# Transformer block: two FFNs, paged differential attention, RWKV-style chunk recurrence

A Trainium2 kernel in raw Bass, and a series of changes to it. Each change is traced through the code, then its result is given.

Dense products run as numbered units. SyncE loads weight columns into `stg`, ScalarE and VectorE split them into a high and a low part, and TensorE sums three partial products into `dense[0]` or `dense[1]`, three PSUM banks each. ScalarE and VectorE evacuate those banks, and buffers of different phases share one SBUF arena. The recurrence runs `NC` = 16 chunks of 64 tokens, in which Pool builds block-diagonal operands, TensorE multiplies, and ScalarE and VectorE copy results out of PSUM, often one partition half each. All order between engines comes from the semaphores of `Events`, where `LINES` puts several events on one semaphore with a base count; VectorE also drains after every instruction through `in_turn`.

## The inputs

The reference program's inputs, by name, type and shape:

~~~text
x_prompt: float32 [1, 1024, 1024]
x_sample: float32 [8, 1, 1024]
cache_k: float32 [1, 160, 128, 8, 64]
cache_v: float32 [1, 160, 128, 4, 128]
state_wkv: float32 [1, 8, 8, 64, 64]
state_shift: float32 [1, 8, 1792]
page_table: int32 [8, 16]
ffn1_norm: float32 [1, 1024]
ffn1_up: float32 [1, 1024, 5632]
ffn1_down: float32 [1, 2816, 1024]
mix_norm: float32 [1, 1024]
w_in: float32 [1, 1024, 5376]
gate_bias: float32 [1, 2048]
rw_mu: float32 [1, 1792]
rw_w0: float32 [1, 512]
rw_w2: float32 [1, 64, 512]
rw_a0: float32 [1, 512]
rw_a2: float32 [1, 64, 512]
rw_g2: float32 [1, 128, 512]
rw_k_k: float32 [1, 512]
rw_k_a: float32 [1, 512]
rw_r_k: float32 [1, 8, 64]
rw_ln_w: float32 [1, 512]
rw_ln_b: float32 [1, 512]
da_lq1: float32 [1, 64]
da_lk1: float32 [1, 64]
da_lq2: float32 [1, 64]
da_lk2: float32 [1, 64]
da_subln: float32 [1, 512]
w_proj_a: float32 [1, 512, 1024]
w_proj_b: float32 [1, 512, 1024]
w_out: float32 [1, 1024, 1024]
ffn2_norm: float32 [1, 1024]
ffn2_up: float32 [1, 1024, 5632]
ffn2_down: float32 [1, 2816, 1024]
final_norm: float32 [1024]
~~~

## The kernel

This version passes the check below. Parts that the changes do not touch are left out, as marked.

~~~python
import concourse.bass as bass
from concourse import mybir
from concourse.alu_op_type import AluOpType as ALU
from contextlib import ExitStack
import math
import numpy as np
F32 = mybir.dt.float32
F32R = mybir.dt.float32r
I32 = mybir.dt.int32
ACT = mybir.ActivationFunctionType
AX = mybir.AxisListType.X
ds = bass.ds
P = 128
D = 1024
KT = D // P
NP = 1024
NS = 8
NT = NP + NS
NCH = 3
CH = NT // NCH
FT = 22
GROUP = 8
RW = 512
RW_COLS = 3 * RW + 256
ZT = RW_COLS // P
HP = 4
QT0, VT0, GT0 = ZT, ZT + 2 * HP, ZT + 3 * HP
GT = 2 * KT
C = 64
NC = NP // C
PAGES = 16
PAGE = 128
N_PHYS = 160
EPS = 1e-6
GN_EPS = 1e-5 * 64 * 64
LAM_INIT = 0.8 - 0.6 * math.exp(0.0)
SCALE = 64 ** -0.5
LOGDECAY = -math.exp(-0.5)
LEVELS = 5
PARAMS = [("ffn1_norm", 8), ("mix_norm", 8), ("ffn2_norm", 8), ("final_norm", 8), ("gate_bias", 16),
          ("rw_mu", ZT), ("rw_w0", 4), ("rw_a0", 4), ("rw_k_k", 4), ("rw_k_a", 4), ("rw_r_k", 4),
          ("rw_ln_w", 4), ("rw_ln_b", 4), ("da_subln", 4)]
ROW = {}
NROWS = 0
# ... lines 45 to 49 left out
CONST_COLS = [("ident", 128), ("ones", 128), ("block_ones", 128), ("top_ones", 128), ("bottom_ones", 128),
              ("causal", 128), ("ident_stack", 64), ("strict_st", 64), ("incl_st", 64),
              ("pair_ts", 64), ("pair_st", 64)] + [(f"level{l}", 64) for l in range(LEVELS)]
CONST_AT = {}
NCONST = 0
# ... lines 55 to 60 left out
    def put(name, a):
        table[:, CONST_AT[name]:CONST_AT[name] + a.shape[1]] = a
# ... lines 63 to 76 left out
        put(f"level{l}", ((s // (2 * half) == t // (2 * half)) & (s // half % 2 == 0) & (t // half % 2 == 1)) * 1.0)
    pos = np.concatenate([np.arange(NP), np.full(NS, PAGES * PAGE)]).astype(np.float32)
    inv = (np.float32(10000.0) ** (-np.arange(32, dtype=np.float32) / np.float32(32))).astype(np.float32)
    ang = (pos[None, :] * inv[r % 32][:, None]).astype(np.float32)
    sign = np.where(r % 64 < 32, 1.0, -1.0).astype(np.float32)[:, None]
    rot = np.stack([np.cos(ang), np.sin(ang) * sign], 1).astype(np.float32)
    fresh = np.broadcast_to((np.arange(NP) % C != 0).astype(np.float32), (P, NP)).copy()
    return table, rot, fresh
LINES = [
    [("x_moved1", 4), ("lam_exp", 1), ("k_tok_made", 9), ("probs_made", 64), ("q_bc", NS), ("s_exp", 2), ("o_sq", HP),
     ("z_act", 2), ("lora_act", 2 * HP), ("ck_p", 2 * NC), ("y_sq", HP), ("yb_high", HP), ("merge_high", KT), ("y_moved1", 4)],
    [("w_lo_moved", 32), ("o_root", HP), ("kk_sq", HP), ("ck_tok_moved", 4 * NC), ("y_root", HP)],
    [("o_moved", 32), ("w_sample", HP), ("ck_r_moved", NC), ("ya_high", HP)],
    [("kk_norm", HP), ("ck_t1_act", LEVELS * NC)],
    [("par_trans", 1), ("x_trans", KT), ("lam_sums", 1), ("v_trans", 9), ("scores_done", 32), ("s_self", 1),
     ("q_rows", NS), ("s_sum", 1), ("o_sq_sum", HP), ("z_rows_trans", 1), ("lora_made", HP), ("ck_gram", NC),
     ("wkv_trans", 1), ("rows_made", HP), ("y_sum", HP), ("y_trans", 9)],
    [("k_trans", 9), ("w_trans_lo", 32), ("kk_sum", HP), ("ck_tok", NC), ("y_sq_sum", HP)],
    [("w_trans_hi", 16), ("ck_r", NC), ("bonus_sum", HP)],
# ... lines 96 to 102 left out
     ("ld_made", HP), ("ck_bt", NC), ("state_new", HP), ("y_var", HP)],
    [("ck_kt", NC),
     ("bonus_prod", HP), ("merged", KT)],
    [("ck_rt", NC)],
    [("pre_done", HP), ("y_final", HP)],
    [("ck_x", NC), ("ya_split", HP)],
    [("w_ready", 32), ("ck_aak", 2 * NC)],
    [("w_hi_moved", 16), ("ck_ar", 2 * NC)],
]
class Events(dict):
    def __init__(self, nc, ctx):
        super().__init__()
        self.nc, self.ctx, self.base = nc, ctx, {}
        for line in LINES:
            shared, total = self.make(line[0][0]), 0
            for name, n in line:
                self[name], self.base[name] = shared, total
                total += n
    def make(self, name):
        return self.ctx.enter_context(self.nc.semaphore("s_" + name))
    def __missing__(self, name):
        self[name] = self.make(name)
        return self[name]
    def at(self, name, n):
        return self[name], n + self.base.get(name, 0)
def build(nc, A):
    ctx = ExitStack()
    with ctx:
        ev = Events(nc, ctx)
        base = (nc.sbuf_base + 63) // 64 * 64
        TILE = NT * 4
        place = [base]
        def at(name, cols, offset=None, dt=F32):
            if offset is None:
                offset = place[0]
                place[0] = (place[0] + cols * 4 + 31) // 32 * 32
            return nc.alloc_sbuf_tensor_at(name, [P, cols], dt, offset=offset)
# ... lines 140 to 144 left out
        def tiles(name, first, n, dt=F32):
            return at(name, n * NT, arena + first * TILE, dt)[:, :].rearrange("p (k n) -> p k n", n=NT)
        def cols(name, first, n):
            return at(name, n, arena + first * TILE)[:, :]
        T = at("tmp", 2 * NT)[:, :].rearrange("p (s n) -> p s n", n=NT)
# ... lines 150 to 161 left out
        def K(name, n=None):
            width = n or dict(CONST_COLS)[name]
            return const[:, CONST_AT[name]:CONST_AT[name] + width]
        def param(name, i=0, n=1):
            return par[:, ROW[name] + i:ROW[name] + i + n]
        X = tiles("x_res", 0, KT)
        H = [tiles("h_hi", 8, KT, F32R), tiles("h_lo", 16, KT, F32R)]
        G = [tiles("ff_hi", 24, GROUP, F32R), tiles("ff_lo", 32, GROUP, F32R)]
# ... lines 170 to 172 left out
        Q = tiles("q_rot", 0, HP)
# ... lines 174 to 182 left out
        SC = cols("score_sums", 26, 1024)
# ... lines 184 to 190 left out
        Z = tiles("z_mix", 24, ZT)
        Rf, Kf, Vf = Z[:, 0:4], Z[:, 4:8], Z[:, 8:12]
        CUM = tiles("cum_y", 4, HP)
# ... lines 194 to 201 left out
        def work(n, two=False):
            w, i = (wk2, 1) if two else (wk, 0)
            assert used[i] + n <= (2 if two else 8) * NT
            used[i] += n
            return w[:, used[i] - n:used[i]]
        def h4(a):
            return a.rearrange("p (h n) -> p h n", h=HP)
# ... lines 209 to 229 left out
        YA = [tiles("ya_hi", 16, HP, F32R), tiles("ya_lo", 20, HP, F32R)]
        YB = [tiles("yb_hi", 8, HP, F32R), tiles("yb_lo", 12, HP, F32R)]
        M = [tiles("merged_hi", 32, KT, F32R), tiles("merged_lo", 24, KT, F32R)]
        gring = tiles("gate_ring", 4, 4).rearrange("p (s a) n -> p s a n", a=2)
        yout = [cols(f"y_out{s}", 24 + s, D) for s in range(2)]
        x_save = nc.dram_tensor("x_save", (KT, P, NT), F32).ap()
        g_save = nc.dram_tensor("gate_save", (GT, P, NT), F32).ap()
        PS = ctx.enter_context(nc.psum_tensor("ps", [P, 8, 512], F32))
        PSf = PS[:, :, :].rearrange("p a n -> p (a n)")
        dense = [PS[:, 3 * s:3 * s + 3, 0:CH] for s in range(2)]
        def ch3(a):
            return a.rearrange("p (c n) -> p c n", c=NCH)
        def ps4(bank, first=0, n=64):
            return PS[:, bank, first:first + HP * n].rearrange("p (h n) -> p h n", h=HP)
        def rows(name):
            return A[name].rearrange("(r n) -> r n", n=P) if len(A[name].shape) == 1 else \
                A[name].rearrange("l (r n) -> (l r) n", n=P)
# ... lines 247 to 251 left out
        GROUPS = [(0, 8), (8, 8), (16, 6)]
        PAIRS_FFN = FT + len(GROUPS) * KT // 2
        AT_QK = PAIRS_FFN
        AT_V = AT_QK + HP
        AT_GATES = AT_V + HP // 2
        AT_Z = AT_GATES + GT // 2
        AT_MERGE = AT_Z + ZT // 2
        AT_OUT = AT_MERGE + KT // 2
        AT_FFN2 = AT_OUT + KT // 2
        def loop(eng, n, body, end=False):
            if n - end > 0:
                with eng.Fori(0, n - end) as i:
                    body(i, False)
            if end:
                body(n - 1, True)
        def flat(a):
            return a.rearrange("p a n -> p (a n)")
        def bc(a, n):
            return a.broadcast_to([a.shape[0], a.shape[1], n])
        def over_heads(a):
            return a.unsqueeze(1).broadcast_to([a.shape[0], HP, a.shape[1]])
        halves = (slice(0, 64), slice(64, 128))
        def settle(eng):
            if eng is nc.scalar:
                nc.scalar.activation(idle[:, 0:1], idle[:, 1:2], ACT.Copy)
            else:
                nc.gpsimd.tensor_tensor(idle[:, 2:3], idle[:, 1:2], idle[:, 1:2], ALU.add)
            eng.drain()
        VIEW_SC = SC.rearrange("p (b g m) -> p b g m", b=NS, g=PAGES)
        VIEW_W = Wp.rearrange("p (b g h) -> p b g h", b=NS, g=PAGES)
        block = ctx.enter_context(nc.Block())
        @block.sync
        def _(sp):
            def load_unit(s, c, src, nk=KT, second=None):
                sp.wait_ge(*ev.at(f"w_split{s}", c))
                h = HP
                sp.dma_start(stg[s][:, 0:h, :], src[:, 0:h]).then_inc(ev[f"w_loaded{s}"], 16)
                sp.dma_start(stg[s][:, h:nk, :], src[:, h:nk] if second is None else second)\
                    .then_inc(ev[f"w_loaded{s}"], 16)
# ... lines 291 to 307 left out
            def ffn_loads(first, up, down):
                for j0, n in GROUPS:
                    with sp.Fori(0, n) as i:
                        for s in range(2):
                            load_unit(s, i + first, wsrc[up][:, :, ds((i + (j0 + s * FT)) * P, P)])
                    first += n
                    with sp.Fori(0, KT // 2) as i:
                        for s in range(2):
                            load_unit(s, i + first, wsrc[down][:, j0:j0 + n, ds((i * 2 + s) * P, P)], n)
                    first += KT // 2
            def w_loads(first, name, tile, n):
                with sp.Fori(0, n // 2) as i:
                    for s in range(2):
                        load_unit(s, i + first, wsrc[name][:, :, ds((i * 2 + (tile + s)) * P, P)])
# ... lines 322 to 342 left out
            w_loads(AT_Z, "w_in", 0, ZT)
            sp.wait_ge(*ev.at("unit_done1", AT_MERGE))
            sp.wait_ge(*ev.at("v_used3", NS))
            sp.dma_start(lw2[0:64, :], A["rw_w2"][0]).then_inc(ev["lora_loaded"], 16)
            sp.dma_start(lw2[64:128, :], A["rw_a2"][0]).then_inc(ev["lora_loaded"], 16)
# ... lines 348 to 362 left out
        def _(pool):
            pool.wait_ge(*ev.at("h_ready", 2 * KT))
            pool.dma_start(x_save.rearrange("k p n -> p k n"), X).then_inc(ev["x_saved"], 16)
            pool.dma_start(rot, A["const_rotary"]).then_inc(ev["rotary_loaded"], 16)
            with pool.Fori(0, GT // 2) as i:
                for s in range(2):
# ... lines 369 to 382 left out
            pool.wait_ge(*ev.at("s_max_part", 1))
            nc.gpsimd.partition_all_reduce(smax, smaxp, P, bass.bass_isa.ReduceOp.max).then_inc(ev["s_max_all"], 1)
            pool.wait_ge(*ev.at("z_rows_made", 1))
            pool.dma_start(A["shift_prompt"][0].rearrange("b (m p) -> (b m) p", p=P), zrow[0:ZT, :])\
                .then_inc(ev["z_stored"], 16)
            pool.dma_start(A["shift_sample"][0].rearrange("b (m p) -> (b m) p", p=P), zrow[ZT:9 * ZT, :])\
                .then_inc(ev["z_stored"], 16)
            pool.wait_ge(*ev.at("ck_zeroed", 1))
            with pool.Fori(0, NC) as c:
                for dst, src, ready in ((atd, ar[:, :, 0, :], "ck_at"), (btd, bts, "ck_bt"), (ktd, kts, "ck_kt")):
                    pool.wait_ge(*ev.at(ready, c + 1))
                    settle(nc.gpsimd)
                    for q in halves:
                        nc.gpsimd.tensor_copy(dst[q, :, q], src[q])
                        pool.drain()
                for q in halves:
                    nc.gpsimd.tensor_copy(vtd[q, :, q], Vf[q, :, ds(c * C, C)]).then_inc(ev["ck_diag"], 1)
                    pool.drain()
            pool.wait_ge(*ev.at("wkv_made", 2))
            for two in range(2):
                pool.dma_start(A["wkv_prompt"][0, 0].rearrange("(h two) i j -> two i h j", two=2)[two],
                               wfin[halves[two]]).then_inc(ev["wkv_stored"], 16)
            for h in range(HP):
                pool.wait_ge(*ev.at("state_new", h + 1))
                for b in range(NS):
                    pool.dma_start(A["wkv_sample"][0, b].rearrange("h i j -> (h i) j")[h * P:(h + 1) * P, :],
                                   St[:, h, b, :]).then_inc(ev["state_stored"], 16)
            pool.wait_ge(*ev.at("ya_split", HP))
            pool.wait_ge(*ev.at("gate_saved0", 16 * (GT // 2)))
            pool.wait_ge(*ev.at("gate_saved1", 16 * (GT // 2)))
            with pool.Fori(0, KT // 2) as i:
                for s in range(2):
# ... lines 415 to 419 left out
            pool.wait_ge(*ev.at("merged", KT))
            pool.wait_ge(*ev.at("x_saved", 16))
            pool.dma_start(X, x_save.rearrange("k p n -> p k n")).then_inc(ev["x_back"], 16)
            for t in range(9):
                pool.wait_ge(*ev.at(f"y_moved{t % 2}", t // 2 + 1))
                dst = A["y_prompt"][0, t * P:(t + 1) * P, :] if t < 8 else A["y_sample"][:, 0, :]
                pool.dma_start(dst, yout[t % 2][0:P if t < 8 else NS, :]).then_inc(ev[f"y_stored{t % 2}"], 16)
            for name, n in (("y_stored0", 5), ("y_stored1", 4), ("v_stored", 9), ("k_stored0", 5), ("k_stored1", 4),
                            ("z_stored", 2), ("wkv_stored", 2), ("state_stored", HP * NS)):
                pool.wait_ge(*ev.at(name, 16 * n))
        @block.scalar
        def _(act):
            sc = nc.scalar
            def split(s, c):
                act.wait_ge(*ev.at(f"w_loaded{s}", (c + 1) * 32))
                act.wait_ge(*ev.at(f"unit_done{s}", c))
                sc.activation(whi[s], stg[s], ACT.Copy).then_inc(ev[f"w_high{s}"], 1)
            for k in range(1, KT, 2):
                act.wait_ge(*ev.at("x_trans", k + 1))
                sc.activation(X[:, k, :], PSf[:, 1536:1536 + NT], ACT.Copy).then_inc(ev["x_moved1"], 1)
            def norm(n, high=True):
                for k in range(KT):
# ... lines 442 to 448 left out
                if high:
                    for k in range(KT):
                        act.wait_ge(*ev.at("h_full", n * KT + k + 1))
                        sc.activation(H[0][:, k, :], T[:, k % 2, :], ACT.Copy).then_inc(ev["h_high"], 1)
            def ffn(first, pairs, last):
                for gi, (j0, n) in enumerate(GROUPS):
                    def up(i, end):
                        c = i + first
                        split(1, c)
                        act.wait_ge(*ev.at("unit_done0", c + 1))
                        act.wait_ge(*ev.at("ff_full", i + pairs))
                        sc.activation(ch3(T[:, 0, :]), dense[0], ACT.Silu).then_inc(ev["psum_free0"], 1)
                        split(0, c + 1)
                        act.wait_ge(*ev.at("ff_full", i + (pairs + 1)))
                        settle(nc.scalar)
                        sc.activation(flat(G[0][:, ds(i, 1), :]), T[:, 1, :], ACT.Copy).then_inc(ev["ff_high"], 1)
                    loop(act, n, up)
                    first += n
                    pairs += n
                    def down(i, end):
                        split(1, i + first)
                        if not end:
                            split(0, i + (first + 1))
# ... lines 472 to 477 left out
            def qk(i, end):
                split(1, i + AT_QK)
                split(0, i + (AT_QK + 1))
            loop(act, HP, qk)
            def values(i, end):
                for s in range(2):
                    split(1 - s, i + (AT_V + s))
                    act.wait_ge(*ev.at(f"unit_done{s}", i + (AT_V + 1)))
                    settle(nc.scalar)
                    sc.activation(flat(Vt[:, ds(i * 2 + s, 1), :]).rearrange("p (c n) -> p c n", c=NCH), dense[s],
                                  ACT.Copy).then_inc(ev[f"psum_free{s}"], 1)
            loop(act, HP // 2, values)
            def gates(i, end):
                for s in range(2):
                    if s == 0 or not end:
                        split(1 - s, i + (AT_GATES + s))
                    act.wait_ge(*ev.at(f"unit_done{s}", i + (AT_GATES + 1)))
                    act.wait_ge(*ev.at(f"gate_saved{s}", 16 * i))
                    settle(nc.scalar)
                    sc.activation(ch3(T[:, s, :]), dense[s], ACT.Sigmoid,
                                  bias=par[:, ds(i * 2 + (ROW["gate_bias"] + s), 1)]).then_inc(ev[f"psum_free{s}"], 1)
# ... lines 499 to 511 left out
            for step in range(8 * HP):
# ... lines 513 to 522 left out
                lo = min(4, qi + 1) * P
                sc.activation(wT[s][:, 0:lo], PS[:, 4, 0:lo], ACT.Copy).then_inc(ev["w_lo_moved"], 1)
                act.wait_ge(*ev.at("o_done", step + 1))
                sc.activation(Q[:, step % HP, qi * P:(qi + 1) * P], PS[:, 6 + s, 0:P], ACT.Copy)\
                    .then_inc(ev["o_moved"], 1)
            with act.Fori(0, NS) as b:
                act.wait_ge(*ev.at("q_rows", b + 1))
                act.wait_ge(*ev.at("k_used3", b))
                sc.activation(Qbc, PS[:, 6, :], ACT.Copy).then_inc(ev["q_bc"], 1)
            act.wait_ge(*ev.at("s_shifted", 2))
            sc.activation(SC, SC, ACT.Exp, scale=SCALE).then_inc(ev["s_exp"], 1)
# ... lines 534 to 543 left out
            def z_raw(i, end):
                for s in range(2):
                    if s == 0 or not end:
                        split(1 - s, i + (AT_Z + s))
                    act.wait_ge(*ev.at(f"unit_done{s}", i + (AT_Z + 1)))
                    act.wait_ge(*ev.at(f"z_mixed{s}", i))
                    sc.activation(ch3(T[:, s, :]), dense[s], ACT.Copy).then_inc(ev[f"psum_free{s}"], 1)
            loop(act, ZT // 2, z_raw, True)
            act.wait_ge(*ev.at("z_mixed0", ZT // 2))
            act.wait_ge(*ev.at("z_mixed1", ZT // 2))
            sc.activation(Z[0:64, 12, :], Z[0:64, 12, :], ACT.Tanh).then_inc(ev["z_act"], 1)
            sc.activation(Z[:, 13, :], Z[:, 13, :], ACT.Sigmoid).then_inc(ev["z_act"], 1)
# ... lines 556 to 565 left out
                sc.activation(ch3(T[:, 1, :]), dense[0], ACT.Sqrt).then_inc(ev["kk_norm"], 1)
            with act.Fori(0, NC) as c:
                act.wait_ge(*ev.at("pre_done", HP))
                act.wait_ge(*ev.at("ck_zeroed", 1))
                act.wait_ge(*ev.at("ck_state", c))
                settle(nc.scalar)
                sc.activation(Pb[:, :, 1:65], CUM[:, :, ds(c * C, C)], ACT.Exp).then_inc(ev["ck_p"], 1)
                sc.activation(Pinv, CUM[:, :, ds(c * C, C)], ACT.Exp, scale=-1.0).then_inc(ev["ck_p"], 1)
                act.wait_ge(*ev.at("ck_tok", c + 1))
                sc.activation(vts, ps4(7), ACT.Copy).then_inc(ev["ck_tok_moved"], 1)
                sc.activation(vtok, ps4(5, 0, 128), ACT.Copy).then_inc(ev["ck_tok_moved"], 1)
                sc.activation(btok, ps4(3, 0, 128), ACT.Copy).then_inc(ev["ck_tok_moved"], 1)
                sc.activation(ktok, ps4(4, 0, 128), ACT.Copy).then_inc(ev["ck_tok_moved"], 1)
                act.wait_ge(*ev.at("ck_r", c + 1))
                sc.activation(Rs, ps4(6), ACT.Copy).then_inc(ev["ck_r_moved"], 1)
                for l in range(LEVELS):
                    act.wait_ge(*ev.at("ck_t1", c * LEVELS + (l + 1)))
                    q = halves[1]
                    if l < LEVELS - 1:
                        sc.activation(T1s[q], ps4(0)[q], ACT.Copy)
                    sc.activation(T1d[q, :, q], ps4(0)[q], ACT.Copy).then_inc(ev["ck_t1_act"], 1)
                act.wait_ge(*ev.at("ck_u", c + 1))
                q = halves[1]
                sc.activation(Us[q], ps4(5)[q], ACT.Copy)
                sc.activation(Ud[q, :, q], ps4(5)[q], ACT.Copy).then_inc(ev["ck_u_act"], 1)
                act.wait_ge(*ev.at("ck_y", c + 1))
                settle(nc.scalar)
                sc.activation(CUM[:, :, ds(c * C, C)], ps4(6), ACT.Copy).then_inc(ev["ck_y_out"], 1)
            for h in range(HP):
                act.wait_ge(*ev.at("y_centred", h + 1))
                sc.activation(T[:, 1, :], T[:, 0, :], ACT.Square).then_inc(ev["y_sq"], 1)
                act.wait_ge(*ev.at("y_var", h + 1))
                sc.activation(rstd, rstd, ACT.Sqrt).then_inc(ev["y_root"], 1)
                act.wait_ge(*ev.at("y_final", h + 1))
                sc.activation(YA[0][:, h, :], T[:, 0, :], ACT.Copy).then_inc(ev["ya_high"], 1)
            act.wait_ge(*ev.at("ya_split", HP))
            act.wait_ge(*ev.at("state_stored", 16 * HP * NS))
            act.wait_ge(*ev.at("wkv_stored", 32))
            for h in range(HP):
                sc.activation(YB[0][:, h, :], Q[:, h, :], ACT.Copy).then_inc(ev["yb_high"], 1)
            split(0, AT_MERGE)
            def merge(i, end):
                for s in range(2):
                    split(1 - s, i + (AT_MERGE + s))
                    act.wait_ge(*ev.at("merge_full", i * 2 + (s + 1)))
                    settle(nc.scalar)
                    sc.activation(flat(M[0][:, ds(i * 2 + s, 1), :]), T[:, 0, :], ACT.Copy).then_inc(ev["merge_high"], 1)
            loop(act, KT // 2, merge)
            def out(i, end):
                split(1, i + AT_OUT)
                split(0, i + (AT_OUT + 1))
            loop(act, KT // 2, out)
            norm(2)
            ffn(AT_FFN2, FT, True)
            norm(3, False)
            for t in range(1, 9, 2):
                act.wait_ge(*ev.at("y_trans", t + 1))
                if t >= 3:
                    act.wait_ge(*ev.at("y_stored1", 16 * (t // 2)))
                sc.activation(yout[1], PSf[:, 1024:2048], ACT.Copy).then_inc(ev["y_moved1"], 1)
        @block.vector
        def _(dve):
            v = nc.vector
            def in_turn(instruction):
                dve.drain()
            def split(s, c):
                dve.wait_ge(*ev.at(f"w_high{s}", c + 1))
                in_turn(v.tensor_tensor(wlo[s], stg[s], whi[s].bitcast(F32), ALU.subtract).then_inc(ev[f"w_split{s}"], 1))
            in_turn(v.memset(idle, 0.0))
            dve.wait_ge(*ev.at("par_trans", 1))
            in_turn(v.tensor_copy(par, PS[:, 7, 0:NROWS]).then_inc(ev["par_moved"], 1))
            in_turn(v.tensor_copy(zshift, PS[:, 7, P:P + NS * ZT].rearrange("p (b m) -> p b m", m=ZT)).then_inc(ev["par_moved"], 1))
# ... lines 638 to 653 left out
                def low(k):
                    dve.wait_ge(*ev.at("h_high", n * KT + k + 1))
                    in_turn(v.tensor_tensor(H[1][:, k, :], T[:, k % 2, :], H[0][:, k, :].bitcast(F32), ALU.subtract)\
                        .then_inc(ev["h_ready"], 1))
# ... lines 658 to 665 left out
            def ffn(first, pairs, last):
                for gi, (j0, n) in enumerate(GROUPS):
                    def up(i, end):
                        c = i + first
                        split(1, c)
                        split(0, c + 1)
                        dve.wait_ge(*ev.at("psum_free0", c + 1))
                        dve.wait_ge(*ev.at("unit_done1", c + 1))
                        in_turn(v.tensor_tensor(ch3(T[:, 1, :]), ch3(T[:, 0, :]), dense[1], ALU.mult)\
                            .then_inc(ev["ff_full"], 1))
                        dve.wait_ge(*ev.at("ff_high", i + (pairs + 1)))
                        in_turn(v.tensor_tensor(flat(G[1][:, ds(i, 1), :]), T[:, 1, :],
                                        flat(G[0][:, ds(i, 1), :]).bitcast(F32), ALU.subtract)\
                            .then_inc(ev["psum_free1"], 1))
                    loop(dve, n, up, False)
                    first += n
                    pairs += n
                    def down(i, end):
                        for s in range(2):
                            if s == 0 or not end:
                                split(1 - s, i + (first + s))
                            dve.wait_ge(*ev.at(f"unit_done{s}", i + (first + 1)))
                            xm = flat(X[:, ds(i * 2 + s, 1), :])
                            in_turn(v.scalar_tensor_tensor(ch3(xm), dense[s], 0.5, ch3(xm), ALU.mult, ALU.add)\
                                .then_inc(ev[f"psum_free{s}"], 1))
                    loop(dve, KT // 2, down, last and gi == len(GROUPS) - 1)
                    first += KT // 2
                dve.wait_ge(*ev.at("psum_free0", first))
                dve.wait_ge(*ev.at("psum_free1", first))
                in_turn(v.tensor_copy(small[:, 62:63], param("lambda", 0)).then_inc(ev["x_done"], 1))
# ... lines 696 to 702 left out
                def rope(i, end):
                    for s in range(2):
                        split(1 - s, i + (AT_QK + pair + s))
                        dve.wait_ge(*ev.at(f"unit_done{s}", i + (AT_QK + pair + 1)))
                        for b in range(4):
                            src, to = slice(32 * b, 32 * b + 32), slice(32 * (b ^ 1), 32 * (b ^ 1) + 32)
                            in_turn(v.tensor_tensor(ch3(T[to, s, :]), dense[s][src], ch3(rot[src, 1, :]), ALU.mult))
                        o = flat(dst[:, ds(i * 2 + s, 1), :])
                        in_turn(v.tensor_tensor(ch3(o), dense[s], ch3(rot[:, 0, :]), ALU.mult).then_inc(ev[f"psum_free{s}"], 1))
                        dve.wait_ge(*ev.at(f"psum_free{s}", i + (AT_QK + pair + 1)))
                        in_turn(v.tensor_tensor(o, o, T[:, s, :], ALU.add).then_inc(ev["rope_done"], 1))
# ... lines 714 to 716 left out
            def values(i, end):
                split(1, i + AT_V)
                split(0, i + (AT_V + 1))
            loop(dve, HP // 2, values, False)
            def gates(i, end):
                split(1, i + AT_GATES)
                if not end:
                    split(0, i + (AT_GATES + 1))
# ... lines 725 to 779 left out
            def pages(a):
                return a.rearrange("p (b m) -> p b m", b=NS).unsqueeze(2).broadcast_to([P, NS, PAGES, 2 * HP])
# ... lines 782 to 831 left out
            in_turn(v.tensor_copy(zrow[0:9 * ZT, :], PS[0:9 * ZT, 7, 0:P]).then_inc(ev["z_rows_made"], 1))
            dve.wait_ge(*ev.at("z_mixed0", ZT // 2))
            dve.wait_ge(*ev.at("z_mixed1", ZT // 2))
            dve.wait_ge(*ev.at("lora_loaded", 48))
            for h in range(HP):
# ... lines 837 to 859 left out
            with dve.Fori(0, NC) as c:
# ... lines 861 to 872 left out
                in_turn(v.tensor_tensor(Ys, LTs, over_heads(K("pair_st")), ALU.mult))
                in_turn(v.tensor_tensor(Xs, Xs, over_heads(K("ident_stack")), ALU.add).then_inc(ev["ck_x"], 1))
                for q in halves:
                    in_turn(v.tensor_tensor(aakd[q, :, q], ak[q, :, 0:64], strict[q], ALU.mult).then_inc(ev["ck_aak"], 1))
                in_turn(v.tensor_tensor(Ys, Ys, over_heads(K("ident_stack")), ALU.add))
                in_turn(v.tensor_tensor(arbs, ab[:, :, 64:128], incl, ALU.mult).then_inc(ev["ck_ar"], 1))
                in_turn(v.tensor_tensor(arks, ak[:, :, 64:128], incl, ALU.mult).then_inc(ev["ck_ar"], 1))
                for q in halves:
                    in_turn(v.tensor_copy(Yd[q, :, q], Ys[q]))
                for q in halves:
                    in_turn(v.tensor_tensor(btmd[0][q, :, q], LTs[q], over_heads(K("level0"))[q], ALU.mult)\
                        .then_inc(ev["ck_level"], 1))
                for l in range(LEVELS):
                    q = halves[0]
                    dve.wait_ge(*ev.at("ck_t1", c * LEVELS + (l + 1)))
                    if l < LEVELS - 1:
                        in_turn(v.tensor_copy(T1s[q], ps4(0)[q]))
                    in_turn(v.tensor_copy(T1d[q, :, q], ps4(0)[q]).then_inc(ev["ck_t1_dve"], 1))
                    if l < LEVELS - 1:
                        for q in halves:
                            in_turn(v.tensor_tensor(btmd[(l + 1) % 2][q, :, q], LTs[q], over_heads(K(f"level{l + 1}"))[q], ALU.mult))
                    dve.wait_ge(*ev.at("ck_d", c * LEVELS + (l + 1)))
                    if l < LEVELS - 1:
                        in_turn(v.tensor_tensor(Xs, Xs, ps4(1), ALU.add))
                    in_turn(v.tensor_tensor(Ys, Ys, ps4(1, 256), ALU.add))
                    for q in halves:
                        in_turn(v.tensor_copy(Yd[q, :, q], Ys[q]).then_inc(ev["ck_level"], 1))
                dve.wait_ge(*ev.at("ck_u", c + 1))
                q = halves[0]
                in_turn(v.tensor_copy(Us[q], ps4(5)[q]).then_inc(ev["ck_u_dve"], 1))
                in_turn(v.tensor_copy(Ud[q, :, q], ps4(5)[q]).then_inc(ev["ck_u_dve"], 1))
                dve.wait_ge(*ev.at("ck_y", c + 1))
                in_turn(v.tensor_tensor(Ss, Ss, ps4(7), ALU.add))
                in_turn(v.tensor_tensor(Ss, Ss, bc(Pb[:, :, 64:65], 64), ALU.mult))
                in_turn(v.tensor_copy(Sd[0:64, :, 0:64], Ss[0:64]))
                in_turn(v.tensor_copy(Sd[64:128, :, 64:128], Ss[64:128]).then_inc(ev["ck_state"], 1))
            dve.wait_ge(*ev.at("wkv_trans", 1))
            for q in halves:
                in_turn(v.tensor_copy(wfin[q], ps4(0, 0, 128)[q, :, q]).then_inc(ev["wkv_made"], 1))
            dve.wait_ge(*ev.at("state_loaded", 16 * HP * NS))
            for h in range(HP):
# ... lines 914 to 918 left out
                S = St[:, h]
# ... lines 920 to 972 left out
            def out(i, end):
                for s in range(2):
                    split(1 - s, i + (AT_OUT + s))
                    dve.wait_ge(*ev.at(f"unit_done{s}", i + (AT_OUT + 1)))
                    xm = flat(X[:, ds(i * 2 + s, 1), :])
                    in_turn(v.tensor_tensor(ch3(xm), ch3(xm), dense[s], ALU.add).then_inc(ev[f"psum_free{s}"], 1))
            loop(dve, KT // 2, out, False)
            dve.wait_ge(*ev.at("psum_free0", AT_FFN2))
            dve.wait_ge(*ev.at("psum_free1", AT_FFN2))
            in_turn(v.tensor_copy(small[:, 62:63], param("lambda", 0)).then_inc(ev["x_done"], 1))
            norm(2)
            ffn(AT_FFN2, FT, True)
            norm(3, False)
            for t in range(0, 9, 2):
                n = P if t < 8 else NS
                dve.wait_ge(*ev.at("y_trans", t + 1))
                if t >= 2:
                    dve.wait_ge(*ev.at("y_stored0", 16 * (t // 2)))
                in_turn(v.tensor_copy(yout[0][0:n, :], PSf[0:n, 0:1024]).then_inc(ev["y_moved0"], 1))
        @block.tensor
        def _(pe):
            mm = nc.tensor.matmul
            def product(s, R, nk, k0=0, w0=0):
                for k in range(nk):
                    for n, (w, r) in enumerate(((whi, R[0]), (whi, R[1]), (wlo, R[0]))):
                        for j in range(NCH):
                            last = mm(dense[s][:, j], w[w0][:, k0 + k, :], r[:, k, j * CH:(j + 1) * CH],
                                      start=(k == 0 and n == 0), stop=(k == nk - 1 and n == 2))
                return last
            def unit(s, c, R, nk=KT):
                pe.wait_ge(*ev.at(f"w_split{s}", c + 1))
                pe.wait_ge(*ev.at(f"psum_free{s}", c))
                product(s, R, nk, 0, s).then_inc(ev[f"unit_done{s}"], 1)
            def column_sums(s, what, src):
                for j in range(NCH):
                    last = mm(dense[s][:, j], what, src[:, j * CH:(j + 1) * CH], start=True, stop=True)
                return last
# ... lines 1010 to 1022 left out
            def norm(n):
                for k in range(KT):
                    pe.wait_ge(*ev.at("sq_made", n * KT + k + 1))
                    for j in range(NCH):
                        last = mm(dense[0][:, j], K("ones"), T[:, k % 2, j * CH:(j + 1) * CH],
                                  start=(k == 0), stop=(k == KT - 1))
                    last.then_inc(ev["sq_used"], 1)
            def ffn(first, last):
                for gi, (j0, n) in enumerate(GROUPS):
                    def up(i, end):
                        for s in range(2):
                            unit(s, i + first, H)
                    loop(pe, n, up)
                    first += n
                    pe.wait_ge(*ev.at("psum_free1", first))
                    def down(i, end):
                        for s in range(2):
                            unit(s, i + first, G, n)
# ... lines 1041 to 1047 left out
            def units(first, n, R):
                def body(i, end):
                    for s in range(2):
                        unit(s, i + first, R)
                loop(pe, n // 2, body)
            units(AT_QK, 3 * HP + GT, H)
            pe.wait_ge(*ev.at("lam_prod", 1))
            mm(PS[:, 7, 0:1], K("top_ones"), small[:, 2:3], start=True, stop=True)
            mm(PS[:, 7, 1:2], K("bottom_ones"), small[:, 2:3], start=True, stop=True).then_inc(ev["lam_sums"], 1)
            pe.wait_ge(*ev.at("psum_free0", AT_Z))
            pe.wait_ge(*ev.at("psum_free1", AT_Z))
            pe.wait_ge(*ev.at("rope_done", 2 * HP))
            for t in range(9):
# ... lines 1061 to 1073 left out
            def scores(step):
                qi, h = step // HP, step % HP
                n = (qi + 1) * P
                pe.wait_ge(*ev.at("probs_made", 2 * step))
                for m in range(2):
                    q = halves[m]
                    for j in range(0, n, 512):
                        w = min(512, n - j)
                        last = mm(PSf[:, m * 1024 + j:m * 1024 + j + w], Q[q, h, qi * P:n], Kr[q, h, j:j + w],
                                  start=True, stop=True)
                last.then_inc(ev["scores_done"], 1)
# ... lines 1085 to 1111 left out
            mm(PS[:, 7, 0:32], K("top_ones"), qk_cols, start=True, stop=True)
            mm(PS[:, 7, 32:64], K("bottom_ones"), qk_cols, start=True, stop=True).then_inc(ev["s_self"], 1)
            with pe.Fori(0, NS) as b:
                pe.wait_ge(*ev.at("q_diag", b + 1))
                pe.wait_ge(*ev.at("q_bc", b))
                mm(PS[:, 6, :], K("ones"), Qdg, start=True, stop=True).then_inc(ev["q_rows"], 1)
            pe.wait_ge(*ev.at("s_self_moved", 2))
            pe.wait_ge(*ev.at("s_sum_part", 1))
            mm(PS[:, 7, 0:64], K("ones"), smaxp, start=True, stop=True).then_inc(ev["s_sum"], 1)
            pe.wait_ge(*ev.at("s_weights", 2))
            pe.wait_ge(*ev.at("q_bc", NS))
# ... lines 1123 to 1142 left out
            pe.wait_ge(*ev.at("z_last", ZT))
            nc.tensor.transpose(PS[0:9 * ZT, 7, 0:P], flat(zlast), K("ident")).then_inc(ev["z_rows_trans"], 1)
            pe.wait_ge(*ev.at("psum_free0", AT_MERGE))
            pe.wait_ge(*ev.at("psum_free1", AT_MERGE))
            pe.wait_ge(*ev.at("lora_loaded", 48))
            pe.wait_ge(*ev.at("z_act", 2))
# ... lines 1149 to 1162 left out
            with pe.Fori(0, NC) as c:
                pe.wait_ge(*ev.at("ck_diag", c * 2 + 2))
                pe.wait_ge(*ev.at("ck_rt", c + 1))
                pe.wait_ge(*ev.at("ck_y_out", c))
                for h in range(HP):
                    mm(ps4(0, 0, 128)[:, h], btd[:, h], ar[:, h].rearrange("p a t -> p (a t)"), start=True, stop=True)
                for h in range(HP):
                    mm(ps4(1, 0, 128)[:, h], ktd[:, h], ar[:, h].rearrange("p a t -> p (a t)"), start=True, stop=True)
                for h in range(HP):
                    last = mm(ps4(2)[:, h], atd[:, h], bts[:, h], start=True, stop=True)
                last.then_inc(ev["ck_gram"], 1)
                for h in range(HP):
                    mm(ps4(7)[:, h], vtd[:, h], K("ident_stack"), start=True, stop=True)
                    nc.tensor.transpose(ps4(5, 0, 128)[:, h], vtd[:, h], K("ident"))
                    nc.tensor.transpose(ps4(3, 0, 128)[:, h], btd[:, h], K("ident"))
                    last = nc.tensor.transpose(ps4(4, 0, 128)[:, h], ktd[:, h], K("ident"))
                last.then_inc(ev["ck_tok"], 1)
                pe.wait_ge(*ev.at("ck_aak", c * 2 + 2))
                pe.wait_ge(*ev.at("ck_tok_moved", c * 4 + 1))
                pe.wait_ge(*ev.at("ck_state", c))
                for h in range(HP):
                    mm(ps4(6)[:, h], atd[:, h], Ss[:, h], start=True, stop=False)
# ... lines 1185 to 1188 left out
                for l in range(LEVELS):
                    pe.wait_ge(*ev.at("ck_level", c * (2 * LEVELS + 2) + (2 * l + 2)))
                    for h in range(HP):
                        last = mm(ps4(0)[:, h], btmd[l % 2][:, h], Xs[:, h], start=True, stop=True)
                    last.then_inc(ev["ck_t1"], 1)
                    pe.wait_ge(*ev.at("ck_t1_act", c * LEVELS + (l + 1)))
                    pe.wait_ge(*ev.at("ck_t1_dve", c * LEVELS + (l + 1)))
                    if l < LEVELS - 1:
                        for h in range(HP):
# ... lines 1198 to 1200 left out
                    last.then_inc(ev["ck_d"], 1)
                pe.wait_ge(*ev.at("ck_level", (c + 1) * (2 * LEVELS + 2)))
                pe.wait_ge(*ev.at("ck_r_moved", c + 1))
                pe.wait_ge(*ev.at("ck_tok_moved", c * 4 + 4))
                for h in range(HP):
                    last = mm(ps4(5)[:, h], Yd[:, h], Rs[:, h], start=True, stop=True)
                last.then_inc(ev["ck_u"], 1)
                pe.wait_ge(*ev.at("ck_u_act", c + 1))
                pe.wait_ge(*ev.at("ck_u_dve", c * 2 + 2))
                for h in range(HP):
                    mm(ps4(7)[:, h], btok[:, h], Us[:, h], start=True, stop=False)
# ... lines 1212 to 1216 left out
                last.then_inc(ev["ck_y"], 1)
            pe.wait_ge(*ev.at("ck_state", NC))
            for h in range(HP):
                last = nc.tensor.transpose(ps4(0, 0, 128)[:, h], Sd[:, h], K("ident"))
# ... lines 1221 to 1230 left out
            pe.wait_ge(*ev.at("g2_loaded", 16))
            pe.wait_ge(*ev.at("ck_y_out", NC))
            for h in range(HP):
                pe.wait_ge(*ev.at("y_final", h))
# ... lines 1235 to 1243 left out
            def merge(i, end):
                for s in range(2):
                    pe.wait_ge(*ev.at(f"w_split{s}", i + (AT_MERGE + 1)))
                    pe.wait_ge(*ev.at(f"psum_free{s}", i + AT_MERGE))
                    pe.wait_ge(*ev.at(f"psum_free{1 - s}", i + (AT_MERGE + s)))
                    product(0, YA, HP, 0, s)
                    product(1, YB, HP, HP, s).then_inc(ev[f"unit_done{s}"], 1)
# ... lines 1251 to 1267 left out
_INS = ["x_prompt", "x_sample", "cache_k", "cache_v", "state_wkv", "state_shift", "page_table",
# ... lines 1269 to 1272 left out
_OUTS = [("y_prompt", (1, NP, D)), ("y_sample", (NS, 1, D)),
# ... lines 1274 to 1277 left out
def kernel(**inputs):
# ... lines 1279 to 1284 left out
    for name in _INS:
        a = _np.ascontiguousarray(inputs[name])
        arrays["in_" + name] = a
        A[name] = nc.dram_tensor("in_" + name, a.shape, _mybir.dt.from_np(a.dtype), kind="ExternalInput").ap()
    for name, a in zip(("const_table", "const_rotary", "const_fresh"), shape_constants()):
        arrays[name] = _np.ascontiguousarray(a)
        A[name] = nc.dram_tensor(name, a.shape, F32, kind="ExternalInput").ap()
    for name, shape in _OUTS:
        A[name] = nc.dram_tensor("out_" + name, shape, F32, kind="ExternalOutput").ap()
# ... lines 1294 to 1297 left out
~~~

## The check

Each version is built for the chip and then run in the instruction-level simulator with its race detector on. The run must end, and the outputs must be finite and agree with the reference within bounds. A version can fail by a data race (a PSUM bank conflict among them), a semaphore race, a deadlock, NaN or inf, wrong values, a read of memory that it has not written, or a refusal by the build. The simulator fills memory that was never written with NaN and refuses most reads of bytes that still belong to an earlier tile.

## Change 1, to the kernel above

~~~diff
--- before.py
+++ after.py
@@ -572,7 +572,7 @@
                 sc.activation(Pb[:, :, 1:65], CUM[:, :, ds(c * C, C)], ACT.Exp).then_inc(ev["ck_p"], 1)
                 sc.activation(Pinv, CUM[:, :, ds(c * C, C)], ACT.Exp, scale=-1.0).then_inc(ev["ck_p"], 1)
                 act.wait_ge(*ev.at("ck_tok", c + 1))
-                sc.activation(vts, ps4(7), ACT.Copy).then_inc(ev["ck_tok_moved"], 1)
+                sc.activation(vts, ps4(2, 256), ACT.Copy).then_inc(ev["ck_tok_moved"], 1)
                 sc.activation(vtok, ps4(5, 0, 128), ACT.Copy).then_inc(ev["ck_tok_moved"], 1)
                 sc.activation(btok, ps4(3, 0, 128), ACT.Copy).then_inc(ev["ck_tok_moved"], 1)
                 sc.activation(ktok, ps4(4, 0, 128), ACT.Copy).then_inc(ev["ck_tok_moved"], 1)
@@ -580,9 +580,9 @@
                 sc.activation(Rs, ps4(6), ACT.Copy).then_inc(ev["ck_r_moved"], 1)
                 for l in range(LEVELS):
                     act.wait_ge(*ev.at("ck_t1", c * LEVELS + (l + 1)))
+                    if l < LEVELS - 1:
+                        sc.activation(T1s, ps4(0), ACT.Copy)
                     q = halves[1]
-                    if l < LEVELS - 1:
-                        sc.activation(T1s[q], ps4(0)[q], ACT.Copy)
                     sc.activation(T1d[q, :, q], ps4(0)[q], ACT.Copy).then_inc(ev["ck_t1_act"], 1)
                 act.wait_ge(*ev.at("ck_u", c + 1))
                 q = halves[1]
~~~

ScalarE now fills `vts` from `ps4(2, 256)` instead of `ps4(7)`, and copies all of `ps4(0)` into `T1s`. Two things are to be checked: whether the writes of `T1s[0:64]` by ScalarE and VectorE are ordered against each other, and whether columns 256 to 511 of `PS` bank 2 hold the `vtd` product once `ck_tok` is reached.

Behind one count of `ck_t1`, ScalarE issues `sc.activation(T1s, ps4(0), ACT.Copy)` and VectorE copies `ps4(0)[q]` into `T1s[q]` for `halves[0]`. No wait stands between, so both write `T1s[0:64]` and read bank 0 there unordered. That is a fault, but it comes after the `vts` copy in ScalarE's chunk.

TensorE still issues `mm(ps4(7)[:, h], vtd[:, h], K("ident_stack"), start=True, stop=True)`, so at `ck_tok` columns 256 to 511 of bank 2 do not hold that product. Columns 0 to 255 hold the product of `atd` and `bts`, released by `ck_gram`. Pool and DMA cannot reach PSUM and TensorE cannot read it. ScalarE's printed chunk loop never takes `ps4(2)`, so that product's reader is VectorE.

TensorE passes from `ck_gram` to `ck_tok` without a wait, and of this chunk's TensorE events ScalarE awaits only `ck_tok` before reading `ps4(2, 256)`. Nothing orders that read against VectorE's. Disjoint columns do not help, since one bank admits one engine per quadrant. The collision comes in chunk 0, ahead of any wrong value.

Verdict: it fails with a data race.

Result: the version failed with a data race.

~~~text
PsumBankConflict: PSUM bank conflict (core 0): Activation READ(ps) and the earlier DVE READ(ps) both use PSUM bank 2, partitions 0-31, and nothing orders them: the earlier instruction is DVE instruction #761 and engine Activation is only synchronized with DVE instructions through #759. Two engines may not access one 2048-byte PSUM bank within the same 32-partition quadrant at the same time, reads included and whether or not their bytes overlap (here partitions 0-127 on DVE and 0-127 on Activation): the bank is one single-ported RAM per partition and the hardware does not arbitrate. On trn2 the NEFF runs to completion and NRT reports TRAINIUM_NC_ERROR_TYPE_PSUM_COLLISION (NRT_EXEC_COMPLETED_WITH_ERR, code 1004), a colliding read can return corrupted data and a colliding Activation or DVE write is mostly dropped; measured for every pairing of a PE write, an Activation read or write and a DVE read or write in one block, clean across quadrants and across banks. Order the two with a semaphore wait, or put them on different banks. (neuron-cc's scheduler fences such pairs, in a pass concourse does not run; Tile serializes the accesses to each PSUM bank.)
[cut]
~~~

## Change 2, to the kernel above

~~~diff
--- before.py
+++ after.py
@@ -572,7 +572,7 @@
                 sc.activation(Pb[:, :, 1:65], CUM[:, :, ds(c * C, C)], ACT.Exp).then_inc(ev["ck_p"], 1)
                 sc.activation(Pinv, CUM[:, :, ds(c * C, C)], ACT.Exp, scale=-1.0).then_inc(ev["ck_p"], 1)
                 act.wait_ge(*ev.at("ck_tok", c + 1))
-                sc.activation(vts, ps4(7), ACT.Copy).then_inc(ev["ck_tok_moved"], 1)
+                sc.activation(vts, ps4(2, 256), ACT.Copy).then_inc(ev["ck_tok_moved"], 1)
                 sc.activation(vtok, ps4(5, 0, 128), ACT.Copy).then_inc(ev["ck_tok_moved"], 1)
                 sc.activation(btok, ps4(3, 0, 128), ACT.Copy).then_inc(ev["ck_tok_moved"], 1)
                 sc.activation(ktok, ps4(4, 0, 128), ACT.Copy).then_inc(ev["ck_tok_moved"], 1)
@@ -1172,7 +1172,7 @@
                     last = mm(ps4(2)[:, h], atd[:, h], bts[:, h], start=True, stop=True)
                 last.then_inc(ev["ck_gram"], 1)
                 for h in range(HP):
-                    mm(ps4(7)[:, h], vtd[:, h], K("ident_stack"), start=True, stop=True)
+                    mm(ps4(2, 256)[:, h], vtd[:, h], K("ident_stack"), start=True, stop=True)
                     nc.tensor.transpose(ps4(5, 0, 128)[:, h], vtd[:, h], K("ident"))
                     nc.tensor.transpose(ps4(3, 0, 128)[:, h], btd[:, h], K("ident"))
                     last = nc.tensor.transpose(ps4(4, 0, 128)[:, h], ktd[:, h], K("ident"))
~~~

The product of `vtd` and `ident_stack` moves from `ps4(7)` to `ps4(2, 256)`, and the copy into `vts` reads it there. Two things are to be checked: whether the new writes to `PS` bank 2 are compatible with reads of `ps4(2)` released by `ck_gram`, and whether columns 256 to 511 of that bank hold nothing else until `vts` is copied.

TensorE writes the product of `atd` and `bts` to `ps4(2)`, all 128 partitions, and raises `ck_gram` on the last of those matmuls. The next instruction in its stream is now `mm(ps4(2, 256)[:, h], vtd[:, h], K("ident_stack"), start=True, stop=True)`, with no wait between. Pool and DMA cannot reach PSUM, and ScalarE's chunk loop, printed whole, neither waits for `ck_gram` nor reads `ps4(2)`. The reads that `ck_gram` releases are therefore VectorE's.

So `ck_gram` lets VectorE into bank 2 while TensorE still has four matmuls, `h` = 0 to 3, to write there. A PSUM bank admits one engine at a time in each 32-partition quadrant, whichever bytes are touched. Nothing orders these writes against the read.

By bytes the layout is clean: `ps4(2)` takes 4 × 64 columns, 0 to 255, and the new product takes 256 to 511. `start=True` clears written-bits, not data. ScalarE's later read of `ps4(2, 256)` behind `ck_tok` is likewise unordered against VectorE's, but the matmuls reach the bank before `ck_tok` rises. Bank 2 collides in the first chunk.

Verdict: it fails with a data race.

Result: the version failed with a data race.

~~~text
PsumBankConflict: PSUM bank conflict (core 0): DVE READ(ps) and the earlier PE WRITE(ps) both use PSUM bank 2, partitions 0-31, and nothing orders them: the earlier instruction is PE instruction #8953 and engine DVE is only synchronized with PE instructions through #8940. Two engines may not access one 2048-byte PSUM bank within the same 32-partition quadrant at the same time, reads included and whether or not their bytes overlap (here partitions 0-127 on PE and 0-127 on DVE): the bank is one single-ported RAM per partition and the hardware does not arbitrate. On trn2 the NEFF runs to completion and NRT reports TRAINIUM_NC_ERROR_TYPE_PSUM_COLLISION (NRT_EXEC_COMPLETED_WITH_ERR, code 1004), a colliding read can return corrupted data and a colliding Activation or DVE write is mostly dropped; measured for every pairing of a PE write, an Activation read or write and a DVE read or write in one block, clean across quadrants and across banks. Order the two with a semaphore wait, or put them on different banks. (neuron-cc's scheduler fences such pairs, in a pass concourse does not run; Tile serializes the accesses to each PSUM bank.)
[cut]
~~~

## Change 3, to the kernel above

This one passes the check and is taken as given; a later change starts from it.

~~~diff
--- before.py
+++ after.py
@@ -109,6 +109,12 @@
     [("w_ready", 32), ("ck_aak", 2 * NC)],
     [("w_hi_moved", 16), ("ck_ar", 2 * NC)],
 ]
+PRIMED = {
+    "scalar": ["ck_y_out"],
+    "vector": ["w_split0", "w_split1", "psum_free0", "psum_free1", "ff_full", "z_mixed0", "z_mixed1",
+               "k_used0", "k_used1", "k_used2", "k_used3", "ck_state"],
+    "tensor": ["unit_done0", "unit_done1", "v_used0", "v_used1", "v_used2", "v_used3"],
+}
 class Events(dict):
     def __init__(self, nc, ctx):
         super().__init__()
@@ -118,6 +124,11 @@
             for name, n in line:
                 self[name], self.base[name] = shared, total
                 total += n
+        for names in PRIMED.values():
+            self.base.update((name, 1) for name in names)
+    def prime(self, eng, engine):
+        for name in PRIMED[engine]:
+            eng.sem_inc(self[name], 1)
     def make(self, name):
         return self.ctx.enter_context(self.nc.semaphore("s_" + name))
     def __missing__(self, name):
@@ -429,6 +440,7 @@
                 pool.wait_ge(*ev.at(name, 16 * n))
         @block.scalar
         def _(act):
+            ev.prime(act, "scalar")
             sc = nc.scalar
             def split(s, c):
                 act.wait_ge(*ev.at(f"w_loaded{s}", (c + 1) * 32))
@@ -625,6 +637,7 @@
                 sc.activation(yout[1], PSf[:, 1024:2048], ACT.Copy).then_inc(ev["y_moved1"], 1)
         @block.vector
         def _(dve):
+            ev.prime(dve, "vector")
             v = nc.vector
             def in_turn(instruction):
                 dve.drain()
@@ -991,6 +1004,7 @@
                 in_turn(v.tensor_copy(yout[0][0:n, :], PSf[0:n, 0:1024]).then_inc(ev["y_moved0"], 1))
         @block.tensor
         def _(pe):
+            ev.prime(pe, "tensor")
             mm = nc.tensor.matmul
             def product(s, R, nk, k0=0, w0=0):
                 for k in range(nk):
~~~

## Change 4, on top of change 3

~~~diff
--- before.py
+++ after.py
@@ -83,6 +83,8 @@
     fresh = np.broadcast_to((np.arange(NP) % C != 0).astype(np.float32), (P, NP)).copy()
     return table, rot, fresh
 LINES = [
+    [("x_saved", 16), ("gate_saved0", 8 * GT)],
+    [("rotary_loaded", 16), ("gate_saved1", 8 * GT)],
     [("x_moved1", 4), ("lam_exp", 1), ("k_tok_made", 9), ("probs_made", 64), ("q_bc", NS), ("s_exp", 2), ("o_sq", HP),
      ("z_act", 2), ("lora_act", 2 * HP), ("ck_p", 2 * NC), ("y_sq", HP), ("yb_high", HP), ("merge_high", KT), ("y_moved1", 4)],
     [("w_lo_moved", 32), ("o_root", HP), ("kk_sq", HP), ("ck_tok_moved", 4 * NC), ("y_root", HP)],
~~~

`x_saved` and `gate_saved0` now share one semaphore, as do `rotary_loaded` and `gate_saved1`, with the gate counts based at 16. Two things are to be checked: whether the first gate DMA on each semaphore is issued only after the earlier DMA's 16 counts have arrived, and whether the `gates` wait at `i` = 0, now for 16, can always be met.

`x_saved` keeps base 0 and `gate_saved0` gets 16; `rotary_loaded` keeps 0 and `gate_saved1` gets 16. Pool issues the `x_save` and `rot` DMAs ahead of its loop `with pool.Fori(0, GT // 2) as i:`. A gate store carries the tile that ScalarE's Sigmoid writes to `T[:, s, :]`. That Sigmoid stands behind `act.wait_ge(*ev.at(f"gate_saved{s}", 16 * i))`, which at `i` = 0 now asks for 16. The Trainium skill (DMA: Bandwidth & Descriptors) states that only the full 16 means all data landed. The first 16 on each semaphore thus come from the earlier DMA alone, and the gate store follows them.

That wait is always met. Pool issues the two DMAs once `h_ready` reaches `2 * KT` = 16, which is two norms of 8. ScalarE reaches `gates` only after `qk` and `values`, whose units multiply that `H`. Neither DMA needs a gate.

Eight stores of 16 per semaphore bring it to 144, and Pool's waits for `16 * (GT // 2)` become 16 + 128 = 144. `x_saved` at 16 is long passed by then.

Verdict: it passes the check.

Result: the version passed the check.

## Change 5, to the kernel above

~~~diff
--- before.py
+++ after.py
@@ -276,7 +276,6 @@
                 nc.scalar.activation(idle[:, 0:1], idle[:, 1:2], ACT.Copy)
             else:
                 nc.gpsimd.tensor_tensor(idle[:, 2:3], idle[:, 1:2], idle[:, 1:2], ALU.add)
-            eng.drain()
         VIEW_SC = SC.rearrange("p (b g m) -> p b g m", b=NS, g=PAGES)
         VIEW_W = Wp.rearrange("p (b g h) -> p b g h", b=NS, g=PAGES)
         block = ctx.enter_context(nc.Block())
~~~

`settle` keeps its small `idle` instruction on ScalarE or Pool but no longer drains the engine after it. Two things are to be checked: whether the instruction after each `settle` is still ordered behind the preceding waits and the engine's own earlier accesses to the same bytes, and whether successive writes to `idle[:, 0:1]` and `idle[:, 2:3]` stay ordered without the drain.

In `values` ScalarE waits for `unit_done{s}`, runs `settle`, then copies `dense[s]` into `Vt`. The wait stands ahead of both in one FIFO queue, so the copy keeps its order behind TensorE, and each trip writes a new tile of `Vt`. `ff_full` before the `G[0]` copy and `gate_saved{s}` before the Sigmoid work the same way.

Successive `settle` calls write the same `idle[:, 0:1]`. At `i` = 0, `s` = 0, the order is the `whi[1]` copy raising `w_high1`, `settle`, then the `Vt` copy raising `psum_free0`. At `s` = 1 the second `settle` waits for `unit_done1` at `AT_V + 1`. That unit needs `w_split1`, which needs `w_high1`, raised ahead of the first `settle`; its `psum_free1` count dates from the rotary phase. Nothing awaited there follows the first write.

The Trainium skill (ScalarE: Activation LUTs) states that back-to-back ACTIVATEs overlap, so issue order does not finish the first write. Both writes put the same zero there, so a chip would not be harmed, but the race detector finds two unordered writes to `idle`.

Verdict: it fails with a data race.

Result: the version failed with a data race.

~~~text
RaceCondition: Single-core race (core 0)
WRITE(idle_63) without proper synchronization with prior op WRITE(idle_63) which is Activation instruction #183, but this WRITE is only synchronized with Activation instructions through #182.
Prior Instruction I-1987 : ACT Activation wait:S[s_unit_done0]>=R[Activation_tmp_1977] out=[dt.float32@idle_63_set:[[4, 128], [1, 1]]] in=[dt.float32@idle_63_set+1:[[4, 128], [1, 1]], 0, 1, 0] func=ActivationFunctionType.Copy 
Current Instruction I-2005 : ACT Activation wait:S[s_unit_done1]>=R[Activation_tmp_1977] out=[dt.float32@idle_63_set:[[4, 128], [1, 1]]] in=[dt.float32@idle_63_set+1:[[4, 128], [1, 1]], 0, 1, 0] func=ActivationFunctionType.Copy 
~~~
